# A change to a kernel

A Trainium2 kernel in Tile. Each change is traced through the code before it is run; then its result is given, and at the end why.

## The inputs

From the reference program:

~~~python
D_MODEL = 1024
BATCH = 1
SEQ = 2048
DEPTH = 1
GLA_HEADS = 4
GLA_DK = 64
GLA_DV = 128
GLA_QK_WIDTH = GLA_HEADS * GLA_DK
GLA_WIDTH = GLA_HEADS * GLA_DV
GATE_RANK = 16
GATE_NORMALIZER = 16.0
CHUNK = 64
CONV_WIDTH = D_MODEL // 2
CONV_GROUPS = 8
CONV_K = 3
MIX_WIDTH = GLA_WIDTH + CONV_WIDTH
D_FF = int(math.ceil(8 * D_MODEL / 3 / 256) * 256)
NORM_EPS = 1e-6
COL_Q = GLA_QK_WIDTH
COL_K = GLA_QK_WIDTH
COL_V = GLA_WIDTH
COL_G = GLA_WIDTH
COL_A = GATE_RANK
COL_CB = CONV_WIDTH
COL_CC = CONV_WIDTH
COL_CH = CONV_WIDTH
IN_COLS = COL_Q + COL_K + COL_V + COL_G + COL_A + COL_CB + COL_CC + COL_CH
kernel_name = "hymba_gla_shortconv_block"
_drawn_inputs = setup_inputs
def setup_inputs(seed: int = 0) -> dict:
    key = jax.random.key(seed)
    ks = jax.random.split(key, 16)
    f32 = jnp.float32
    n = lambda k, shape, scale: (jax.random.normal(k, shape, f32) * scale)
    return {
        "x": n(ks[0], (BATCH, SEQ, D_MODEL), 1.0),
        "norm1_g": 1.0 + n(ks[1], (DEPTH, D_MODEL), 0.02),
        "w_in": n(ks[2], (DEPTH, D_MODEL, IN_COLS), D_MODEL ** -0.5),
        "w_gate_up": n(ks[3], (DEPTH, GATE_RANK, GLA_QK_WIDTH), GATE_RANK ** -0.5),
        "b_gate": n(ks[4], (DEPTH, GLA_QK_WIDTH), 0.01),
        "gla_norm_g": 1.0 + n(ks[5], (DEPTH, GLA_DV), 0.02),
        "conv_w": n(ks[6], (DEPTH, CONV_K, CONV_WIDTH), CONV_K ** -0.5),
        "w_out": n(ks[7], (DEPTH, MIX_WIDTH, D_MODEL), MIX_WIDTH ** -0.5),
        "norm2_g": 1.0 + n(ks[8], (DEPTH, D_MODEL), 0.02),
        "w_ffn_gate": n(ks[9], (DEPTH, D_MODEL, D_FF), D_MODEL ** -0.5),
        "w_ffn_up": n(ks[10], (DEPTH, D_MODEL, D_FF), D_MODEL ** -0.5),
        "w_ffn_down": n(ks[11], (DEPTH, D_FF, D_MODEL), D_FF ** -0.5),
        "norm_f_g": 1.0 + n(ks[12], (D_MODEL,), 0.02),
    }
def setup_inputs(seed=0):
    import zlib
    import numpy as np
    out = dict(_drawn_inputs(seed))
    spreads = {}
    factors = {'b_gate': 8.0, 'gla_norm_g': 6.834, 'norm2_g': 4.98, 'norm_f_g': 2.887}
    for name, (base, spread) in spreads.items():
        noise = np.random.default_rng([zlib.crc32(name.encode()), seed]).standard_normal(out[name].shape)
        drawn = base * np.exp(spread * noise) if base else spread * noise
        out[name] = __import__('jax').numpy.asarray(drawn.astype(out[name].dtype))
    for name, factor in factors.items():
        out[name] = (out[name] * factor).astype(out[name].dtype)
    return out
~~~

## The kernel

This version passes the check below.

~~~python
from contextlib import ExitStack
from itertools import chain
import concourse.bass as bass
import concourse.tile as tile
from concourse import mybir
from concourse._compat import with_exitstack
from concourse.masks import make_identity
F32 = mybir.dt.float32
F32R = mybir.dt.float32r
U32 = mybir.dt.uint32
AF = mybir.ActivationFunctionType
ALU = mybir.AluOpType
PSUM = bass.MemoryType.PSUM
DRAM = bass.MemoryType.DRAM
P = 128
D = 1024
SEQ = 2048
PB = 512
NB = SEQ // PB
KD = D // P
PT = PB // P
HEADS = 4
DFF = 2816
NF = DFF // P
GROUPS = (0, 2, 5, 8)
LAST_GROUP = GROUPS[-1]
EPS = 1e-6
PRODUCTS = [
    ("A11", "B11"), ("S2", "T2"), ("S1", "T1"), ("S3", "T3"),
    ("A12", "B21"), ("A22", "T4"), ("S4", "B22"),
]
C_G1, C_G2, C_GF, C_BG, C_GN, C_CW = 0, 8, 16, 24, 26, 27
N_SMALL = 39
@with_exitstack
def tile_hymba_block(ctx, tc, x, xt, win, wa, wgu, wout, wffn, wdown, wdown_first, small, out):
    nc = tc.nc
    act, dve, pool, pe = nc.scalar, nc.vector, nc.gpsimd, nc.tensor
    def pool_of(name, bufs, **kw):
        return ctx.enter_context(tc.tile_pool(name=name, bufs=bufs, **kw))
    const = pool_of("const", 1)
    opp = pool_of("opp", 28)
    rawp = pool_of("rawp", 2)
    wqp = pool_of("wqp", 4)
    tp = pool_of("tp", 9)
    bx = pool_of("bx", 11)
    tiny = pool_of("tiny", 2)
    ps = pool_of("ps", 8, space=PSUM)
    dram = pool_of("dram", 1, space=DRAM)
    ident = const.tile([P, P], F32, name="ident")
    make_identity(nc, ident)
    ones = const.tile([P, P], F32, name="ones")
    dve.memset(ones[:], 1.0)
    mask = const.tile([P, 2, P], F32, name="mask")
    dve.memset(mask[:], 1.0)
    pool.affine_select(
        out=mask[:], in_=mask[:], compare_op=ALU.is_ge, fill=0.0, base=0,
        pattern=[[0, 2], [1, P]], channel_multiplier=-1,
    )
    one_t = ones[:, 0:1]
    sml = const.tile([P, N_SMALL], F32, name="sml")
    nc.sync.dma_start(sml[:], small)
    wgu_sb = const.tile([P, 256], F32, name="wgu_sb")
    wa_sb = const.tile([P, KD, 32], F32, name="wa_sb")
    scores = const.tile([P, HEADS, P], F32, name="scores")
    dve.memset(scores[:], 0.0)
    carry = const.tile([P, HEADS, P], F32, name="carry")
    dve.memset(carry[:], 0.0)
    state = [const.tile([P, P], F32, name=f"state{i}") for i in range(2)]
    halo = const.tile([P, 4, 2], F32, name="halo")
    dve.memset(halo[:], 0.0)
    def scratch(name, n):
        return [
            [dram.tile([P, PB], F32, name=f"{name}{b}_{i}") for i in range(n)] for b in range(NB)
        ]
    s_kq, s_d, s_v, s_g = scratch("sk", 4), scratch("sd", 2), scratch("sv", 4), scratch("sg", 4)
    s_mix, s_x1 = scratch("sm", 4), scratch("sx", KD)
    s_act = [
        [
            {
                n: dram.tile([P, PB], F32, name=f"sa{half}_{m}_{n}")
                for n in ("B11", "B12", "B21", "B22", "T1", "T2", "T3", "T4")
            }
            for m in range(NF // 2)
        ]
        for half in range(2)
    ]
    s_gla = [dram.tile([P, HEADS, PB], F32, name=f"sgla{b}") for b in range(NB)]
    s_rb = [dram.tile([P, PB], F32, name=f"srb{b}") for b in range(NB)]
    def col(c):
        return sml[:, c : c + 1]
    def bank(name="mm"):
        return ps.tile([P, PB], F32, name=name, tag="mm")
    def tt(name):
        return tp.tile([P, PB], F32, name=name, tag="t")
    def bt(name, shape=(P, PB)):
        return bx.tile(list(shape), F32, name=name, tag="b")
    def load(dst, src):
        return nc.sync.dma_start(dst, src)
    def store(dst, src):
        nc.scalar.dma_start(dst, src)
    last_hi, marks = [], [None]
    def split(src, hi, lo):
        last_hi[:] = [act.activation(hi, src, AF.Copy)]
        return dve.tensor_tensor(lo, src, hi.bitcast(F32), ALU.subtract)
    def rsqrt(y, v, l, y0):
        act.activation(l, v, AF.Ln)
        act.activation(y0, l, AF.Exp, scale=-0.5)
        dve.tensor_tensor(l, y0, y0, ALU.mult)
        dve.scalar_tensor_tensor(l, l, -0.5, v, ALU.mult, ALU.mult)
        dve.scalar_tensor_tensor(y, l, 1.5, y0, ALU.add, ALU.mult)
    def column_rstd(ssq, n):
        tot = bank("tot")
        pe.matmul(tot[:], ones[:], ssq[:], start=True, stop=True)
        finish_rstd(ssq, tot, n)
        return ssq
    def finish_rstd(v, tot, n):
        l, y0 = bt("l"), bt("y0")
        dve.tensor_scalar(v[:], tot[:], 1.0 / n, EPS, ALU.mult, ALU.add)
        rsqrt(v[:], v[:], l[:], y0[:])
    background = []
    pace = [0]
    def step():
        while background:
            try:
                next(background[0])
                return
            except StopIteration:
                background.pop(0)
    def tick():
        pace[0] += 1
        if pace[0] % 2 == 0:
            step()
    def drain_background(until=lambda: False):
        while background and not until():
            step()
    def split_op(src):
        o = opp.tile([P, 2, PB], F32R, name="op", tag="op")
        split(src, o[:, 0, :], o[:, 1, :])
        return o
    def no_operands():
        return {b: [] for _, b in PRODUCTS}
    def build(quad, ops, split_first=False):
        def put(n, src):
            ops[n].append(split_op(src[:]))
        def finish(k, t1, b12):
            b22 = quad(k + 4, 1)
            pool.tensor_tensor(t1[:], b22[:], t1[:], ALU.subtract)
            put("T2", t1)
            pool.tensor_tensor(b12[:], b22[:], b12[:], ALU.subtract)
            put("T3", b12)
            b21 = quad(k + 4, 0)
            put("B21", b21)
            pool.tensor_tensor(t1[:], t1[:], b21[:], ALU.subtract)
            put("T4", t1)
            put("B22", b22)
        if split_first:
            t1, b12 = [], []
            for k in range(4):
                t1.append(quad(k, 0))
                put("B11", t1[k])
            for k in range(4):
                b12.append(quad(k, 1))
                pool.tensor_tensor(t1[k][:], b12[k][:], t1[k][:], ALU.subtract)
                put("T1", t1[k])
            for k in range(4):
                finish(k, t1[k], b12[k])
            return
        for k in range(4):
            b11, b12 = quad(k, 0), quad(k, 1)
            t1 = bt("t1")
            put("B11", b11)
            pool.tensor_tensor(t1[:], b12[:], b11[:], ALU.subtract)
            put("T1", t1)
            finish(k, t1, b12)
    def build_first(quad, w, later):
        ops = {b: [] for _, b in PRODUCTS}
        h, o = {}, {}
        quarters = ("A11", "A12"), ("A21", "A22")
        los = []
        for j in range(2):
            for r in range(2):
                o[r, j] = bank()
            for k in range(KD):
                with ExitStack() as stack:
                    if len(los) > 1:
                        stack.enter_context(tc.issue_after(los[-2].ins))
                    h[k, j] = quad(k, j)
                x = opp.tile([P, 2, PB], F32R, name="op", tag="op")
                los.append(split(h[k, j][:], x[:, 0, :], x[:, 1, :]))
                if (j, k) == (0, 3):
                    rbs[1] = column_rstd(later, D)
                name = ("B11", "B12")[j] if k < 4 else ("B21", "B22")[j]
                ops.setdefault(name, []).append(x)
                c = slice(k % 4 * P, (k % 4 + 1) * P)
                for r in range(2):
                    q = w[quarters[r][k // 4]]
                    pe.matmul(o[r, j][:], q[:, 0, c], x[:, 0, :], start=k == 0, stop=False)
                    pe.matmul(o[r, j][:], q[:, 0, c], x[:, 1, :], start=False, stop=False)
                    pe.matmul(o[r, j][:], q[:, 1, c], x[:, 0, :], start=False, stop=k == KD - 1)
        for k in range(4):
            t1 = bt("t1")
            b11, b12, b21, b22 = h[k, 0], h[k, 1], h[k + 4, 0], h[k + 4, 1]
            for n, y, a, b in (
                ("T1", t1, b12, b11), ("T2", t1, b22, t1), ("T3", b12, b22, b12), ("T4", t1, t1, b21)
            ):
                pool.tensor_tensor(y[:], a[:], b[:], ALU.subtract)
                ops[n].append(split_op(y[:]))
        return ops, [(r, j, o[r, j], True) for j in range(2) for r in range(2)]
    def weight_quarter(src):
        n = src.shape[-1]
        h = wqp.tile([P, 2, PB], F32R, name="wq", tag="wq")[:, :, 0:n]
        split(src, h[:, 0, :], h[:, 1, :])
        return h
    def raw_weights(src):
        n = src.shape[-1]
        raw = rawp.tile([P, 4 * PB], F32, name="raw", tag="raw")[:, 0 : 4 * n]
        raw = raw.rearrange("p (a n) -> p a n", a=4)
        load(raw, src)
        return raw
    def unit_weights(src):
        raw = raw_weights(src)
        n = src.shape[-1]
        a11, a12, a22, a21 = [raw[:, i, :] for i in range(4)]
        s1 = rawp.tile([P, PB], F32, name="s1", tag="s1", bufs=1)[:, 0:n]
        w = {"A11": weight_quarter(a11)}
        pool.tensor_tensor(s1, a21, a22, ALU.add)
        pool.tensor_tensor(a21, a11, a21, ALU.subtract)
        pool.tensor_tensor(a11, s1, a11, ALU.subtract)
        w["S2"] = weight_quarter(a11)
        w["S1"] = weight_quarter(s1)
        w["S3"] = weight_quarter(a21)
        w["A12"] = weight_quarter(a12)
        w["A22"] = weight_quarter(a22)
        pool.tensor_tensor(a12, a12, a11, ALU.subtract)
        w["S4"] = weight_quarter(a12)
        return w
    def product_step(o, w, op, k, first):
        n = len(op)
        c = slice(k * P, (k + 1) * P)
        wh, wl = w[:, 0, c], w[:, 1, c]
        xh, xl = op[k][:, 0, :], op[k][:, 1, :]
        pe.matmul(o[:], wh, xh, start=first and k == 0, stop=False, skip_group_check=True)
        pe.matmul(o[:], wh, xl, start=False, stop=False, skip_group_check=True)
        return pe.matmul(o[:], wl, xh, start=False, stop=k == n - 1, skip_group_check=True)
    def unit(src, ops, wide=()):
        w = unit_weights(src)
        o = [None] * 7
        def mul(i, bank_of=None):
            if i in wide:
                return
            o[i] = bank() if bank_of is None else o[bank_of]
            n, m = PRODUCTS[i]
            for k in range(len(ops[m])):
                product_step(o[i], w[n], ops[m], k, bank_of is None)
            tick()
        for i in wide:
            o[i] = bank()
        for k in range(4 if wide else 0):
            for i in wide:
                n, m = PRODUCTS[i]
                product_step(o[i], w[n], ops[m], k, True)
            step()
        mul(0)
        p1 = tt("p1")
        act.activation(p1[:], o[0][:], AF.Copy)
        mul(1)
        u2 = tt("u2")
        marks.append(dve.tensor_tensor(u2[:], o[1][:], p1[:], ALU.add))
        mul(2)
        if wide:
            mul(3)
            dve.tensor_tensor(p1[:], u2[:], o[3][:], ALU.add)
        else:
            mul(3, 1)
            dve.tensor_tensor(p1[:], o[1][:], p1[:], ALU.add)
        c22 = tt("c22")
        dve.tensor_tensor(c22[:], o[2][:], p1[:], ALU.add)
        if wide:
            dve.tensor_tensor(u2[:], u2[:], o[2][:], ALU.add)
            mul(4)
            c11 = tt("c11")
            act.activation(c11[:], o[0][:], AF.Copy)
            dve.tensor_tensor(c11[:], o[4][:], c11[:], ALU.add)
        else:
            mul(4, 0)
            c11 = o[0]
        mul(5)
        dve.tensor_tensor(p1[:], p1[:], o[5][:], ALU.subtract)
        mul(6, None if wide else 2)
        dve.tensor_tensor(u2[:], u2[:], o[6 if wide else 2][:], ALU.add)
        return [(0, 0, c11, not wide), (1, 1, c22, False), (1, 0, p1, False), (0, 1, u2, False)]
    def settled(c, in_psum):
        if not in_psum:
            return c
        s = tt("c11")
        act.activation(s[:], c[:], AF.Copy)
        return s
    last_silu = []
    def silu(c, in_psum):
        s = tt("sg") if in_psum else c
        last_silu[:] = [act.activation(s[:], c[:], AF.Silu)]
        return s
    rbs = {}
    def row_stats(b):
        ssq = tiny.tile([P, PT, 2], F32, name="ssq", tag="ssq")
        for t in range(PT):
            for e in range(2):
                xn = bt("xn")
                r0 = b * PB + t * P
                load(xn[:], x[r0 : r0 + P, e * PB : (e + 1) * PB])
                act.activation(xn[:], xn[:], AF.Square, accum_out=ssq[:, t, e : e + 1])
            yield
        v, l, y0 = [tiny.tile([P, PT], F32, name=n, tag=n) for n in ("msq", "rl", "ry")]
        dve.tensor_tensor(v[:], ssq[:, :, 0], ssq[:, :, 1], ALU.add)
        dve.tensor_scalar(v[:], v[:], 1.0 / D, EPS, ALU.mult, ALU.add)
        rsqrt(v[:], v[:], l[:], y0[:])
        rb_ps = bank("rb_ps")
        for t in range(PT):
            rep = tiny.tile([P, P], F32, name="rep", tag="rep")
            dve.tensor_copy(rep[:], v[:, t : t + 1].to_broadcast([P, P]))
            pe.transpose(rb_ps[:, t * P : (t + 1) * P], rep[:], ident[:])
        rb = bt("rb2")
        act.activation(rb[:], rb_ps[:], AF.Copy)
        store(s_rb[b][:], rb[:])
    raws, first_weights, last_load = {}, {}, []
    def first_stats():
        for j in range(2):
            for k in range(KD):
                h = bt("h") if j else tt("h")
                raws[j, k] = h
                last_load[:] = [load(h[:], xt[j, :, k, :])]
            if j == 0:
                raw = raw_weights(win[0])
        ssq = [tiny.tile([P, PB], F32, name="rb2", tag="rb") for _ in range(2)]
        for j in range(2):
            for k in range(KD):
                if k == 0:
                    act.activation(ssq[j][:], raws[j, k][:], AF.Square)
                else:
                    q = opp.tile([P, 2, PB], F32, name="q", tag="op")
                    act.activation(q[:, 0, :], raws[j, k][:], AF.Square)
                    add = pool if j else dve
                    add.tensor_tensor(ssq[j][:], ssq[j][:], q[:, 0, :], ALU.add)
            if j == 0:
                rbs[0] = column_rstd(ssq[0], D)
                for n, i in (("A11", 0), ("A21", 3), ("A12", 1), ("A22", 2)):
                    first_weights[n] = weight_quarter(raw[:, i, :])
        return ssq[1]
    def scaled(src, g, rb, h=None):
        if h is None:
            h = bt("h")
            load(h[:], src)
        dve.scalar_tensor_tensor(h[:], h[:], g, rb[:], ALU.mult, ALU.mult)
        return h
    def build_h(half, later):
        a = [bank("a_ps") for _ in range(2)]
        for j in range(2):
            b = 2 * half + j
            if half:
                rbs[b] = tiny.tile([P, PB], F32, name="rb2", tag="rb")
                load(rbs[b][:], s_rb[b][:])
        def quad(k, j):
            h = scaled(
                xt[2 * half + j, :, k, :], col(C_G1 + k), rbs[2 * half + j],
                raws.get((2 * half + j, k)),
            )
            p0 = 32 * (k % 4)
            pe.matmul(
                a[j][p0 : p0 + 32, :], wa_sb[:, k, :], h[:], start=k < 4, stop=k >= 4,
                tile_position=(0, p0), skip_group_check=True,
            )
            return h
        first = None
        if half == 0:
            ops, first = build_first(quad, first_weights, later)
        else:
            ops = no_operands()
            build(quad, ops)
        a_sb = [bt("a_sb") for _ in range(2)]
        for j in range(2):
            act.activation(a_sb[j][:], a[j][:], AF.Copy)
            background.append(forget_gate(2 * half + j, a_sb[j]))
        return ops, first
    def forget_gate(b, a_sb):
        em, dn, el = [
            tiny.tile([P, 2, PT], F32, name=n, tag=n, bufs=4) for n in ("em", "dn", "el")
        ]
        for i in range(2):
            z = bank("z")
            pe.matmul(z[:], wgu_sb[:, i * P : (i + 1) * P], a_sb[:], start=True, stop=True)
            bg = col(C_BG + i)
            t1, t2 = bt("g1"), bt("g2")
            act.activation(t1[:], z[:], AF.Abs, bias=bg)
            dve.tensor_scalar(t2[:], z[:], bg, 0.0, ALU.add, ALU.min)
            act.activation(t1[:], t1[:], AF.Exp, scale=-1.0)
            act.activation(t1[:], t1[:], AF.Ln, bias=one_t)
            dve.tensor_tensor(t2[:], t2[:], t1[:], ALU.subtract)
            for t in range(PT):
                s = slice(t * P, (t + 1) * P)
                dve.tensor_tensor_scan(t1[:, s], ones[:], t2[:, s], 0.0, ALU.mult, ALU.add)
            bs = t1.rearrange("p (a b) -> p a b", b=P)
            dd = t2.rearrange("p (a b) -> p a b", b=P)
            act.activation(em[:, i, :], bs[:, :, 63], AF.Exp, scale=1.0 / 16.0)
            dve.tensor_tensor(dd, bs, bs[:, :, 63:64].to_broadcast([P, PT, P]), ALU.subtract)
            act.activation(el[:, i, :], dd[:, :, P - 1], AF.Exp, scale=1.0 / 16.0)
            dve.tensor_tensor(dn[:, i, :], em[:, i, :], el[:, i, :], ALU.mult)
            store(s_d[b][i][:], t2[:])
            yield
        decays[b] = em, dn, el
    def in_proj(half, ops, first):
        def units():
            for u in range(12):
                with ExitStack() as stack:
                    if half == 0 and u == 1:
                        stack.enter_context(tc.issue_after(last_load[0].ins))
                    yield first if u == 0 and first else unit(win[u], ops)
        units = units()
        for dst, i0 in ((s_kq, 0), (s_kq, 2), (s_v, 0), (s_v, 2)):
            for r, j, c, p in next(units):
                store(dst[2 * half + j][i0 + r][:], settled(c, p)[:])
        for i0 in (0, 2):
            for r, j, c, p in next(units):
                store(s_g[2 * half + j][i0 + r][:], silu(c, p)[:])
        background.append(gla_half(half))
        for i0 in (0, 2):
            cc = {(r, j): settled(c, p) for r, j, c, p in next(units)}
            ch = {(r, j): c for r, j, c, _ in next(units)}
            for r in range(2):
                i = i0 + r
                for j in range(2):
                    s = tp.tile([P, PB + 2], F32, name="u", tag="t")
                    dve.tensor_tensor(s[:, 2:], ch[r, j][:], cc[r, j][:], ALU.mult)
                    dve.tensor_copy(s[:, 0:2], halo[:, i, :])
                    dve.tensor_copy(halo[:, i, :], s[:, PB : PB + 2])
                    y = cc[r, j]
                    dve.tensor_scalar(y[:], s[:, 0:PB], col(C_CW + i), None, ALU.mult)
                    for n in (1, 2):
                        dve.scalar_tensor_tensor(
                            y[:], s[:, n : n + PB], col(C_CW + 4 * n + i), y[:], ALU.mult, ALU.add
                        )
            for r, j, c, _ in next(units):
                y = cc[r, j]
                dve.tensor_tensor(y[:], c[:], y[:], ALU.mult)
                store(s_mix[2 * half + j][i0 + r][:], y[:])
    def gla_half(half):
        chunks = [(b, t) for b in (2 * half, 2 * half + 1) for t in range(PT)]
        with tc.issue_after(last_silu[0].ins):
            tables = act.preload_act_table_set("natural_log_exp_and_others")
        with tc.issue_after(tables.ins):
            nxt = gla_load(*chunks[0])
        for n, (b, t) in enumerate(chunks):
            cur = nxt
            s = gla_scores(b, t, *cur)
            yield
            if n + 1 < len(chunks):
                nxt = gla_load(*chunks[n + 1])
            o = gla_outputs(b, t, *s)
            yield
            gla_finish(b, t, *o)
            done.add((b, t))
            yield
    decays = {}
    done = set()
    def gla_load(b, t):
        s = slice(t * P, (t + 1) * P)
        kq, e, vt, g = [bt(n, (P, 4, P)) for n in ("kq", "ee", "vt", "gt")]
        for dst, src in ((kq, s_kq[b]), (e[:, 2:4, :], s_d[b]), (vt, s_v[b]), (g, s_g[b])):
            for i, r in enumerate(src):
                load(dst[:, i, :], r[:, s])
        act.activation(e[:, 0:2, :], e[:, 2:4, :], AF.Exp, scale=-1.0 / 16.0)
        act.activation(e[:, 2:4, :], e[:, 2:4, :], AF.Exp, scale=1.0 / 16.0)
        dve.tensor_tensor(kq[:, 0:2, :], kq[:, 0:2, :], e[:, 0:2, :], ALU.mult)
        dve.scalar_tensor_tensor(
            kq[:, 2:4, :], kq[:, 2:4, :], 0.125, e[:, 2:4, :], ALU.mult, ALU.mult
        )
        return kq, e, vt, g
    def gla_scores(b, t, kq, kt, v, g):
        sc = [ps.tile([P, 2, P], F32, name="sc", tag="mm") for _ in range(2)]
        for i in range(2):
            for e in range(2):
                r = slice(64 * e, 64 * e + 64)
                pe.matmul(sc[e][:, i, :], kq[r, i, :], kq[r, 2 + i, :], start=True, stop=True)
        smv = scores.rearrange("p (i e) c -> p e i c", e=2)
        for e in range(2):
            dve.copy_predicated(smv[:, e], mask[:].bitcast(U32), sc[e][:])
        kt_ps = ps.tile([P, 2, P], F32, name="kt_ps", tag="mm")
        for i in range(2):
            pe.transpose(kt_ps[:, i, :], kq[:, i, :], ident[:])
        v_ps = ps.tile([P, HEADS, P], F32, name="v_ps", tag="mm")
        for h in range(HEADS):
            pe.transpose(v_ps[:, h, :], v[:, h, :], ident[:])
        act.activation(kt[:, 0:2, :], kt_ps[:], AF.Copy)
        act.activation(v[:], v_ps[:], AF.Copy)
        if b or t:
            em = decays[b][0]
            for h in range(HEADS):
                i, r = h // 2, slice(64 * (h % 2), 64 * (h % 2) + 64)
                act.activation(carry[r, h, :], state[i][r, :], AF.Copy, scale=em[r, i, t : t + 1])
        return kq, kt, v, g
    def gla_outputs(b, t, kq, kt, v, g):
        first = b == 0 and t == 0
        _, dn, el = decays[b]
        o = ps.tile([P, HEADS, P], F32, name="o_ps", tag="mm")
        for h in range(HEADS):
            pe.matmul(o[:, h, :], scores[:, h, :], v[:, h, :], start=True, stop=first)
            if not first:
                pe.matmul(o[:, h, :], kq[:, 2 + h // 2, :], carry[:, h, :], start=False, stop=True)
        if b < NB - 1 or t < PT - 1:
            kv = ps.tile([P, 2, P], F32, name="kv", tag="mm")
            for i in range(2):
                for e in range(2):
                    pe.matmul(
                        kv[64 * e : 64 * e + 64, i, :], kt[:, i, 64 * e : 64 * e + 64],
                        v[:, 2 * i + e, :], start=True, stop=True,
                    )
            for i in range(2):
                last = el[:, i, t : t + 1]
                if first:
                    dve.tensor_scalar(state[i][:], kv[:, i, :], last, None, ALU.mult)
                else:
                    kvs = tiny.tile([P, P], F32, name="kvs", tag="kvs")
                    dve.tensor_scalar(kvs[:], kv[:, i, :], last, None, ALU.mult)
                    dve.scalar_tensor_tensor(
                        state[i][:], state[i][:], dn[:, i, t : t + 1], kvs[:], ALU.mult, ALU.add
                    )
        ssq, l, y0 = [tiny.tile([P, HEADS], F32, name=n, tag=n) for n in ("hsq", "hl", "hy")]
        sq = tiny.tile([P, P], F32, name="sq", tag="rep")
        for h in range(HEADS):
            act.activation(sq[:], o[:, h, :], AF.Square, accum_out=ssq[:, h : h + 1])
        dve.tensor_scalar(ssq[:], ssq[:], 1.0 / P, EPS, ALU.mult, ALU.add)
        rsqrt(ssq[:], ssq[:], l[:], y0[:])
        osb = bt("osb", (P, HEADS, P))
        rs = ssq[:].rearrange("p (h c) -> p h c", c=1).to_broadcast([P, HEADS, P])
        dve.tensor_tensor(osb[:], o[:], rs, ALU.mult)
        return osb, g
    def gla_finish(b, t, osb, g):
        ot = ps.tile([P, HEADS, P], F32, name="ot", tag="mm")
        for h in range(HEADS):
            pe.transpose(ot[:, h, :], osb[:, h, :], ident[:])
        dve.scalar_tensor_tensor(osb[:], ot[:], col(C_GN), g[:], ALU.mult, ALU.mult)
        store(s_gla[b][:, :, t * P : (t + 1) * P], osb[:])
    def plain_weights(src, n):
        raw = rawp.tile([P, 4, PB], F32, name="raw", tag="raw")
        load(raw[:, 0:n, :], src)
        for i in range(n):
            h = weight_quarter(raw[:, i, :])
            for k in range(4):
                yield h[:, 0, k * P : (k + 1) * P], h[:, 1, k * P : (k + 1) * P]
    def sum_squares(ssq, y, first):
        if first:
            act.activation(ssq[:], y, AF.Square)
        else:
            q = tt("q")
            act.activation(q[:], y, AF.Square)
            pool.tensor_tensor(ssq[:], ssq[:], q[:], ALU.add)
    def build_mix(half):
        ops = []
        for k in range(KD):
            pair = []
            for j in range(2):
                b = 2 * half + j
                m = bt("m")
                load(m[:], s_gla[b][:, k, :] if k < HEADS else s_mix[b][k - HEADS][:])
                pair.append(split_op(m[:]))
            ops.append(pair)
        return ops
    def rb_later(ssq, b):
        for _ in range(4):
            yield
        rb = column_rstd(ssq, D)
        store(s_rb[b][:], rb[:])
        yield
    def out_proj(half, ops):
        ssq = [tiny.tile([P, PB], F32, name=f"ssx{j}", tag=f"ssx{j}", bufs=1) for j in range(2)]
        ws = chain.from_iterable(plain_weights(wout[u], 4) for u in range(4))
        for d0 in range(0, KD, 2):
            o = {(e, j): bank() for e in range(2) for j in range(2)}
            for k in range(KD):
                for e in range(2):
                    wh, wl = next(ws)
                    for j in range(2):
                        m = ops[k][j]
                        pe.matmul(o[e, j][:], wh, m[:, 0, :], start=k == 0, stop=False)
                        pe.matmul(o[e, j][:], wh, m[:, 1, :], start=False, stop=False)
                    for j in range(2):
                        pe.matmul(
                            o[e, j][:], wl, ops[k][j][:, 0, :], start=False, stop=k == KD - 1
                        )
                tick()
            for e in range(2):
                for j in range(2):
                    b, dt = 2 * half + j, d0 + e
                    y = tt("y")
                    load(y[:], xt[b, :, dt, :])
                    dve.tensor_tensor(y[:], y[:], o[e, j][:], ALU.add)
                    store(s_x1[b][dt][:], y[:])
                    sum_squares(ssq[j], y[:], dt == 0)
        for j in range(2):
            background.append(rb_later(ssq[j], 2 * half + j))
    def build_h2(half):
        rb = []
        for j in range(2):
            r = tiny.tile([P, PB], F32, name="rb2", tag="rb")
            load(r[:], s_rb[2 * half + j][:])
            rb.append(r)
        ops, before = no_operands(), marks[-3]
        def quad(k, j):
            with ExitStack() as stack:
                if before is not None:
                    stack.enter_context(tc.issue_after(before.ins))
                return scaled(s_x1[2 * half + j][k][:], col(C_G2 + k), rb[j])
        build(quad, ops, True)
        return ops
    def ffn_up(half, ops):
        for m in range(NF // 2):
            us = unit(wffn[2 * m], ops, range(7) if m == 0 else ())
            sg = {(r, j): silu(c, p) for r, j, c, p in us}
            for r, j, c, _ in unit(wffn[2 * m + 1], ops):
                s = sg[r, j]
                dve.tensor_tensor(s[:], c[:], s[:], ALU.mult)
            b11, b12, b21, b22 = [sg[r, j] for r in range(2) for j in range(2)]
            t1, t2, t3, t4 = [bt(n) for n in ("t1", "t2", "t3", "t4")]
            dst = s_act[half][m]
            for n, y in (("B11", b11), ("B21", b21), ("B22", b22), ("B12", b12)):
                if n != "B12" or half == 1 and m >= LAST_GROUP:
                    store(dst[n][:], y[:])
            for y, p, q in ((t1, b12, b11), (t2, b22, t1), (t3, b22, b12), (t4, t2, b21)):
                pool.tensor_tensor(y[:], p[:], q[:], ALU.subtract)
            background.insert(0, store_later(dst, zip(("T1", "T2", "T3", "T4"), (t1, t2, t3, t4))))
    def store_later(dst, values):
        for n, y in values:
            yield
            with tc.issue_after(last_hi[0].ins):
                store(dst[n][:], y[:])
    def act_op(half, m, n):
        a = bt("av")
        load(a[:], s_act[half][m][n][:])
        return split_op(a[:])
    def ffn_down(half):
        y = {}
        for u, m0 in enumerate(GROUPS):
            ms = range(m0, m0 + (3 if u else 2))
            last = m0 == LAST_GROUP
            if last:
                drain_background()
            ops = {n: [act_op(half, m, n) for m in ms] for _, n in PRODUCTS}
            if u == 0:
                for d in range(KD):
                    pair = opp.tile([P, 2, PB], F32, name="y", tag="op") if d < KD - 1 else None
                    for j in range(2):
                        y[d, j] = bt("y")[:] if pair is None else pair[:, j, :]
                        load(y[d, j], s_x1[2 * half + j][d][:])
            if last and half:
                ssq = [
                    tiny.tile([P, PB], F32, name=f"ssx{j}", tag=f"ssx{j}", bufs=1) for j in range(2)
                ]
            for d0 in range(0, KD, 2):
                src = wdown[4 * u - 4 + d0 // 2] if u else wdown_first[d0 // 2]
                if last and half and d0 == KD - 2:
                    last_unit(src, ops, [act_op(half, m, "B12") for m in ms], y, ssq)
                    break
                for r, j, c, p in unit(src, ops):
                    yy = y[d0 + r, j]
                    eng = dve if p or last and half and r != j else pool
                    eng.tensor_tensor(yy, c[:], yy, ALU.add)
                    if last and half:
                        sum_squares(ssq[j], yy, d0 == 0 and r == j)
                    elif last:
                        store(s_x1[2 * half + j][d0 + r][:], yy)
        if half == 0:
            background.append(finish_later(half))
    def finish_later(half):
        for j in range(2):
            ssq = tiny.tile([P, PB], F32, name="ssx0", tag="ssx0", bufs=1)
            for d in range(KD):
                y = bt("y")
                load(y[:], s_x1[2 * half + j][d][:])
                yield
                sum_squares(ssq, y[:], d == 0)
            yield
            rb = column_rstd(ssq, D)
            for d in range(KD):
                y = bt("y")
                load(y[:], s_x1[2 * half + j][d][:])
                yield
                dve.scalar_tensor_tensor(y[:], y[:], col(C_GF + d), rb[:], ALU.mult, ALU.mult)
                store(out[2 * half + j, :, d, :], y[:])
    def last_unit(src, ops, b12, y, ssq):
        raw = raw_weights(src)
        w = [weight_quarter(raw[:, i, :]) for i in (0, 1, 3, 2)]
        columns = (ops["B11"], ops["B21"]), (b12, ops["B22"])
        with tc.issue_after(last_hi[0].ins):
            act.preload_act_table_set("natural_log_exp_and_others")
        def norm(j, qs):
            tot = bank("tot")
            for i, q in enumerate(qs):
                pe.matmul(tot[:], ones[:], q[:], start=i == 0, stop=i == len(qs) - 1)
            finish_rstd(qs[0], tot, D)
        def scale(j, rb):
            for d in range(KD):
                yy = y[d, j]
                if d % 3 == 1:
                    act.activation(yy, yy, AF.Copy, scale=col(C_GF + d))
                    pool.tensor_tensor(yy, yy, rb[:], ALU.mult)
                else:
                    dve.scalar_tensor_tensor(
                        yy, yy, col(C_GF + d), rb[:], ALU.mult, ALU.mult
                    )
                load(out[2 + j, :, d, :], yy)
        qs = [ssq[:1], ssq[1:]]
        for j in range(2):
            for r in range(2):
                o = bank()
                with ExitStack() as stack:
                    if j or r:
                        stack.enter_context(tc.issue_after(done.ins))
                    for i in range(2):
                        for k in range(len(b12)):
                            done = product_step(o, w[2 * r + i], columns[j][i], k, i == 0)
                yy = y[KD - 2 + r, j]
                dve.tensor_tensor(yy, o[:], yy, ALU.add)
                q = tt("q")
                act.activation(q[:], yy, AF.Square)
                qs[j].append(q)
                if j and not r:
                    norm(0, qs[0])
        norm(1, qs[1])
        for j in range(2):
            scale(j, qs[j][0])
    act.preload_act_table_set("natural_log_exp_and_others")
    later = first_stats()
    load(wa_sb[:], wa)
    load(wgu_sb[:], wgu)
    for half in range(2):
        ops, first = build_h(half, later)
        if half == 0:
            background.extend([row_stats(2), row_stats(3)])
        in_proj(half, ops, first)
    for half in range(2):
        drain_background(lambda: (2 * half + 1, PT - 1) in done)
        out_proj(half, build_mix(half))
    for half in range(2):
        ffn_up(half, build_h2(half))
        ffn_down(half)
    drain_background()
_INS = ["x", "xt", "win", "wa", "wgu", "wout", "wffn", "wdown", "wdown_first", "small"]
_OUTS = [((NB, P, KD, PB), "float32")]
def _layout(i):
    import numpy as np
    c = np.ascontiguousarray
    x = np.asarray(i["x"])[0]
    w = np.asarray(i["w_in"])[0]
    q, k, v, g, a = 0, 256, 512, 1024, 1536
    cb, cc, ch = 1552, 2064, 2576
    def tiles(m, c0):
        return m[:, c0 : c0 + P].reshape(-1, P, P)
    def unit(m, c0, c1):
        t0, t1 = tiles(m, c0), tiles(m, c1)
        quads = [t0[:4], t0[4:], t1[4:], t1[:4]]
        return np.stack(quads).transpose(2, 0, 1, 3).reshape(P, 4, PB)
    win = [unit(w, s, s + P) for s in (k, q, v, v + 256, g, g + 256)]
    for i0 in (0, 256):
        win += [unit(w, s + i0, s + i0 + P) for s in (cc, ch, cb)]
    wa = np.zeros((P, KD, 32), w.dtype)
    wa[:, :, :16] = w[:, a : a + 16].reshape(KD, P, 16).transpose(1, 0, 2)
    wgu = np.zeros((4, 32, 256), w.dtype)
    wgu[:, :16] = np.asarray(i["w_gate_up"])[0]
    wg, wu = np.asarray(i["w_ffn_gate"])[0], np.asarray(i["w_ffn_up"])[0]
    ff = []
    for m in range(NF // 2):
        ff += [unit(s, 2 * m * P, (2 * m + 1) * P) for s in (wg, wu)]
    def stream(m, n, group):
        t = np.stack([tiles(m, d * P) for d in range(KD)])
        t = t.reshape(KD // group, group, -1, P, P).transpose(0, 2, 1, 3, 4).reshape(n, 16, P, P)
        return t.transpose(0, 2, 1, 3).reshape(n, P, 4, PB)
    wd = np.asarray(i["w_ffn_down"])[0]
    def down(m0, n):
        us = []
        for d0 in range(0, KD, 2):
            t0, t1 = [tiles(wd, (d0 + e) * P)[2 * m0 : 2 * (m0 + n)] for e in range(2)]
            us.append(np.stack([t0[0::2], t0[1::2], t1[1::2], t1[0::2]]))
        return np.stack(us).transpose(0, 3, 1, 2, 4).reshape(-1, P, 4, n * P)
    small = np.concatenate(
        [
            np.asarray(i["norm1_g"])[0].reshape(8, P),
            np.asarray(i["norm2_g"])[0].reshape(8, P),
            np.asarray(i["norm_f_g"]).reshape(8, P),
            np.asarray(i["b_gate"])[0].reshape(2, P),
            np.asarray(i["gla_norm_g"])[0].reshape(1, P),
            np.asarray(i["conv_w"])[0].reshape(12, P),
        ]
    ).T
    return {
        "x": c(x),
        "xt": c(x.reshape(NB, PB, KD, P).transpose(0, 3, 2, 1)),
        "win": c(np.stack(win)),
        "wa": wa,
        "wgu": wgu.reshape(P, 256),
        "wout": c(stream(np.asarray(i["w_out"])[0], 4, 2)),
        "wffn": c(np.stack(ff)),
        "wdown": c(np.concatenate([down(m0, 3) for m0 in (2, 5, 8)])),
        "wdown_first": c(down(0, 2)),
        "small": c(small),
    }
def kernel(**inputs):
    import numpy as _np
    import concourse.bacc as _bacc
    import concourse.tile as _tile
    from concourse import mybir as _mybir
    from concourse.bass_utils import run_bass_kernel_spmd as _run
    nc = _bacc.Bacc("TRN2", target_bir_lowering=False, num_devices=1)
    given = _layout(inputs)
    arrays, args = {}, []
    for name in _INS:
        a = given[name]
        arrays[f"in_{name}_dram"] = a
        args.append(
            nc.dram_tensor(
                f"in_{name}_dram", a.shape, _mybir.dt.from_np(a.dtype), kind="ExternalInput"
            ).ap()
        )
    for i, (shape, dtype) in enumerate(_OUTS):
        dt = _mybir.dt.from_np(_np.dtype(dtype))
        args.append(nc.dram_tensor(f"out_{i}_dram", shape, dt, kind="ExternalOutput").ap())
    with _tile.TileContext(nc, schedule_with_timeline_sim=True) as tc:
        tile_hymba_block(tc, *args)
    r = _run(nc, [arrays], core_ids=[0])
    o = r.results[0]["out_0_dram"]
    return o.transpose(0, 3, 2, 1).reshape(1, SEQ, D)
~~~

## The check

Each version is built for the chip and then run in the instruction-level simulator with its race detector on. The run must end, and the outputs must be finite and agree with the reference within bounds. A version can fail by a data race, a semaphore race, a deadlock, NaN or inf, wrong values, a read of memory that it has not written, or a refusal by the build. The simulator fills memory that was never written with NaN and refuses most reads of bytes that still belong to an earlier tile. Tile gives a tile its slot at its first write; tiles of one tag take their slots in the order in which the code first writes them, while other ready work may be reordered; a deadlock over slots is found when the kernel is built.

## Change 1, to the kernel above

~~~diff
--- before.py
+++ after.py
@@ -42,15 +42,18 @@
     rawp = pool_of("rawp", 2)
     wqp = pool_of("wqp", 4)
     tp = pool_of("tp", 9)
-    bx = pool_of("bx", 11)
     tiny = pool_of("tiny", 2)
     ps = pool_of("ps", 8, space=PSUM)
     dram = pool_of("dram", 1, space=DRAM)
-    ident = const.tile([P, P], F32, name="ident")
+    mixing = ExitStack()
+    mixer = mixing.enter_context(tc.tile_pool(name="mixer", bufs=1))
+    mtiny = mixing.enter_context(tc.tile_pool(name="mtiny", bufs=2))
+    bx = [mixing.enter_context(tc.tile_pool(name="bx", bufs=11)), None]
+    ident = mixer.tile([P, P], F32, name="ident")
     make_identity(nc, ident)
     ones = const.tile([P, P], F32, name="ones")
     dve.memset(ones[:], 1.0)
-    mask = const.tile([P, 2, P], F32, name="mask")
+    mask = mixer.tile([P, 2, P], F32, name="mask")
     dve.memset(mask[:], 1.0)
     pool.affine_select(
         out=mask[:], in_=mask[:], compare_op=ALU.is_ge, fill=0.0, base=0,
@@ -59,14 +62,14 @@
     one_t = ones[:, 0:1]
     sml = const.tile([P, N_SMALL], F32, name="sml")
     nc.sync.dma_start(sml[:], small)
-    wgu_sb = const.tile([P, 256], F32, name="wgu_sb")
-    wa_sb = const.tile([P, KD, 32], F32, name="wa_sb")
-    scores = const.tile([P, HEADS, P], F32, name="scores")
+    wgu_sb = mixer.tile([P, 256], F32, name="wgu_sb")
+    wa_sb = mixer.tile([P, KD, 32], F32, name="wa_sb")
+    scores = mixer.tile([P, HEADS, P], F32, name="scores")
     dve.memset(scores[:], 0.0)
-    carry = const.tile([P, HEADS, P], F32, name="carry")
+    carry = mixer.tile([P, HEADS, P], F32, name="carry")
     dve.memset(carry[:], 0.0)
-    state = [const.tile([P, P], F32, name=f"state{i}") for i in range(2)]
-    halo = const.tile([P, 4, 2], F32, name="halo")
+    state = [mixer.tile([P, P], F32, name=f"state{i}") for i in range(2)]
+    halo = mixer.tile([P, 4, 2], F32, name="halo")
     dve.memset(halo[:], 0.0)
     def scratch(name, n):
         return [
@@ -77,7 +80,7 @@
     s_act = [
         [
             {
-                n: dram.tile([P, PB], F32, name=f"sa{half}_{m}_{n}")
+                n: dram.tile([P, 2, PB], F32, name=f"sa{half}_{m}_{n}")
                 for n in ("B11", "B12", "B21", "B22", "T1", "T2", "T3", "T4")
             }
             for m in range(NF // 2)
@@ -93,12 +96,12 @@
     def tt(name):
         return tp.tile([P, PB], F32, name=name, tag="t")
     def bt(name, shape=(P, PB)):
-        return bx.tile(list(shape), F32, name=name, tag="b")
+        return bx[0].tile(list(shape), F32, name=name, tag="b")
     def load(dst, src):
         return nc.sync.dma_start(dst, src)
     def store(dst, src):
         nc.scalar.dma_start(dst, src)
-    last_hi, marks = [], [None]
+    last_hi, marks, raw_loads = [], [None], []
     def split(src, hi, lo):
         last_hi[:] = [act.activation(hi, src, AF.Copy)]
         return dve.tensor_tensor(lo, src, hi.bitcast(F32), ALU.subtract)
@@ -215,7 +218,7 @@
         n = src.shape[-1]
         raw = rawp.tile([P, 4 * PB], F32, name="raw", tag="raw")[:, 0 : 4 * n]
         raw = raw.rearrange("p (a n) -> p a n", a=4)
-        load(raw, src)
+        raw_loads.append(load(raw, src))
         return raw
     def unit_weights(src):
         raw = raw_weights(src)
@@ -302,7 +305,7 @@
         return s
     rbs = {}
     def row_stats(b):
-        ssq = tiny.tile([P, PT, 2], F32, name="ssq", tag="ssq")
+        ssq = mtiny.tile([P, PT, 2], F32, name="ssq", tag="ssq")
         for t in range(PT):
             for e in range(2):
                 xn = bt("xn")
@@ -310,13 +313,13 @@
                 load(xn[:], x[r0 : r0 + P, e * PB : (e + 1) * PB])
                 act.activation(xn[:], xn[:], AF.Square, accum_out=ssq[:, t, e : e + 1])
             yield
-        v, l, y0 = [tiny.tile([P, PT], F32, name=n, tag=n) for n in ("msq", "rl", "ry")]
+        v, l, y0 = [mtiny.tile([P, PT], F32, name=n, tag=n) for n in ("msq", "rl", "ry")]
         dve.tensor_tensor(v[:], ssq[:, :, 0], ssq[:, :, 1], ALU.add)
         dve.tensor_scalar(v[:], v[:], 1.0 / D, EPS, ALU.mult, ALU.add)
         rsqrt(v[:], v[:], l[:], y0[:])
         rb_ps = bank("rb_ps")
         for t in range(PT):
-            rep = tiny.tile([P, P], F32, name="rep", tag="rep")
+            rep = mtiny.tile([P, P], F32, name="rep", tag="rep")
             dve.tensor_copy(rep[:], v[:, t : t + 1].to_broadcast([P, P]))
             pe.transpose(rb_ps[:, t * P : (t + 1) * P], rep[:], ident[:])
         rb = bt("rb2")
@@ -383,7 +386,7 @@
         return ops, first
     def forget_gate(b, a_sb):
         em, dn, el = [
-            tiny.tile([P, 2, PT], F32, name=n, tag=n, bufs=4) for n in ("em", "dn", "el")
+            mtiny.tile([P, 2, PT], F32, name=n, tag=n, bufs=4) for n in ("em", "dn", "el")
         ]
         for i in range(2):
             z = bank("z")
@@ -518,13 +521,13 @@
                 if first:
                     dve.tensor_scalar(state[i][:], kv[:, i, :], last, None, ALU.mult)
                 else:
-                    kvs = tiny.tile([P, P], F32, name="kvs", tag="kvs")
+                    kvs = mtiny.tile([P, P], F32, name="kvs", tag="kvs")
                     dve.tensor_scalar(kvs[:], kv[:, i, :], last, None, ALU.mult)
                     dve.scalar_tensor_tensor(
                         state[i][:], state[i][:], dn[:, i, t : t + 1], kvs[:], ALU.mult, ALU.add
                     )
-        ssq, l, y0 = [tiny.tile([P, HEADS], F32, name=n, tag=n) for n in ("hsq", "hl", "hy")]
-        sq = tiny.tile([P, P], F32, name="sq", tag="rep")
+        ssq, l, y0 = [mtiny.tile([P, HEADS], F32, name=n, tag=n) for n in ("hsq", "hl", "hy")]
+        sq = mtiny.tile([P, P], F32, name="sq", tag="rep")
         for h in range(HEADS):
             act.activation(sq[:], o[:, h, :], AF.Square, accum_out=ssq[:, h : h + 1])
         dve.tensor_scalar(ssq[:], ssq[:], 1.0 / P, EPS, ALU.mult, ALU.add)
@@ -603,9 +606,10 @@
             r = tiny.tile([P, PB], F32, name="rb2", tag="rb")
             load(r[:], s_rb[2 * half + j][:])
             rb.append(r)
-        ops, before = no_operands(), marks[-3]
+        ops, before, loads = no_operands(), marks[-3], raw_loads[-2]
         def quad(k, j):
             with ExitStack() as stack:
+                stack.enter_context(tc.issue_after(loads.ins))
                 if before is not None:
                     stack.enter_context(tc.issue_after(before.ins))
                 return scaled(s_x1[2 * half + j][k][:], col(C_G2 + k), rb[j])
@@ -620,22 +624,23 @@
                 dve.tensor_tensor(s[:], c[:], s[:], ALU.mult)
             b11, b12, b21, b22 = [sg[r, j] for r in range(2) for j in range(2)]
             t1, t2, t3, t4 = [bt(n) for n in ("t1", "t2", "t3", "t4")]
-            dst = s_act[half][m]
-            for n, y in (("B11", b11), ("B21", b21), ("B22", b22), ("B12", b12)):
-                if n != "B12" or half == 1 and m >= LAST_GROUP:
-                    store(dst[n][:], y[:])
             for y, p, q in ((t1, b12, b11), (t2, b22, t1), (t3, b22, b12), (t4, t2, b21)):
                 pool.tensor_tensor(y[:], p[:], q[:], ALU.subtract)
-            background.insert(0, store_later(dst, zip(("T1", "T2", "T3", "T4"), (t1, t2, t3, t4))))
-    def store_later(dst, values):
+            values = [("B11", b11), ("B21", b21), ("B22", b22)]
+            if half == 1 and m >= LAST_GROUP:
+                values.append(("B12", b12))
+            values += [("T1", t1), ("T2", t2), ("T3", t3), ("T4", t4)]
+            background.insert(0, split_later(s_act[half][m], values))
+    def split_later(dst, values):
         for n, y in values:
             yield
-            with tc.issue_after(last_hi[0].ins):
-                store(dst[n][:], y[:])
+            o = bx[1].tile([P, 2, PB], F32R, name="so", tag="so")
+            split(y[:], o[:, 0, :], o[:, 1, :])
+            store(dst[n][:], o[:].bitcast(F32))
     def act_op(half, m, n):
-        a = bt("av")
-        load(a[:], s_act[half][m][n][:])
-        return split_op(a[:])
+        o = opp.tile([P, 2, PB], F32R, name="op", tag="op")
+        load(o[:].bitcast(F32), s_act[half][m][n][:])
+        return o
     def ffn_down(half):
         y = {}
         for u, m0 in enumerate(GROUPS):
@@ -649,7 +654,8 @@
                     pair = opp.tile([P, 2, PB], F32, name="y", tag="op") if d < KD - 1 else None
                     for j in range(2):
                         y[d, j] = bt("y")[:] if pair is None else pair[:, j, :]
-                        load(y[d, j], s_x1[2 * half + j][d][:])
+                        with tc.issue_after(raw_loads[-1].ins):
+                            load(y[d, j], s_x1[2 * half + j][d][:])
             if last and half:
                 ssq = [
                     tiny.tile([P, PB], F32, name=f"ssx{j}", tag=f"ssx{j}", bufs=1) for j in range(2)
@@ -739,6 +745,11 @@
     for half in range(2):
         drain_background(lambda: (2 * half + 1, PT - 1) in done)
         out_proj(half, build_mix(half))
+    mixing.close()
+    bx[:] = [
+        ctx.enter_context(tc.tile_pool(name=n, bufs=bufs, reuse_waits="tile"))
+        for n, bufs in (("fx", 11), ("fo", 3))
+    ]
     for half in range(2):
         ffn_up(half, build_h2(half))
         ffn_down(half)
~~~

### Trace

1. Hunks in order.
   - `bx` becomes a list. `mixer`, `mtiny` and the 11-slot `bx` pool sit on the `mixing` stack; `ident`, `mask`, `wgu_sb`, `wa_sb`, `scores`, `carry`, `state` and `halo` move to `mixer`.
   - `s_act` DRAM tiles grow to [P, 2, PB]; `bt` uses `bx[0]`; `raw_loads` records the raw weight loads.
   - Small tags `ssq`, `msq`, `rl`, `ry`, `rep`, `em`, `dn`, `el`, `kvs`, `hsq`, `hl`, `hy` move to `mtiny`.
   - `build_h2` adds an edge to `raw_loads[-2]`.
   - `ffn_up` no longer stores B11, B21 and B22 at once; `split_later` takes seven or eight values, splits each into tag `so` and stores it.
   - `act_op` loads a ready pair into tag `op`; the `y` loads get an edge to `raw_loads[-1]`.
   - After `out_proj`, `mixing.close()` runs and `fx` (11) and `fo` (3) open.

2. Does anything use a closed pool's tile? `ident`, `mask`, `scores`, `carry` and `state` serve only `row_stats` and the `gla_*` functions. `drain_background(lambda: (2 * half + 1, PT - 1) in done)` ends chunk (3,3) before the close, and `out_proj(1)` gives 32 ticks, 16 steps, for the generator tail and `rb_later(0)` and `(1)`. Pending at the close are `rb_later(2)` and `(3)`; they use `ones` in `const`, `ssx` tags in `tiny`, and `bt`, which by then reads the new `bx[0]`. This closes.

3. Space, in bytes per partition. `ones` 512 + `sml` 160 = 672; `opp` 28 × 4096 = 114688; `rawp` 16384 + 2048 = 18432; `wqp` 16384; `tp` 9 × 2080 = 18720; `tiny` 4 × 2048 = 8192. The sum is 177088. First phase adds `mixer` 8736, `mtiny` 2880, `bx` 22528: 211232. Second phase adds 22528 + 12288: 211904. Against about 212,800 (the Trainium skill's SBUF page gives about 208 KiB usable) about 900 bytes remain.

4. Operands. `load(o[:].bitcast(F32), ...)` is F32 to F32 on the sync queue, so no DMA cast. The bits in DRAM are the hi and lo that `split` wrote as F32R. Shapes are [P, 2, PB] on both sides. Values would equal the earlier ones. Whether the builder wants an F32R writer in front of an F32R matmul is not shown by the printed lines.

5. How many values does `split_later` get through before the next `m`? From m = 1 on, `unit` calls `tick()` after each of 7 products, so the two units of an `m` give 14 ticks, and `pace[0] % 2 == 0` makes that 7 steps. The generator is `for n, y in values: yield`, then the split. Step 1 reaches the first yield; steps 2 to 7 perform B11, B21, B22, T1, T2, T3. T4 is left. The old generator had four values and ended on its fifth step, inside the seven.

6. Who serves the remaining T4? `background.insert(0, split_later(...))` puts the next generator in front, and `step()` runs only `background[0]`. That one is not exhausted in its seven steps either. The wide unit's four extra `step()` calls occur for m = 0, before any insertion. So after m = 1 T4(0) is outstanding; while m = 5 writes its tiles, T4(0) to T4(4) are; while m = 10 writes, T4(0) to T4(9), ten tiles.

7. Effect on tag `b` in `fx`, 11 slots. Each `m` first-writes t1, t2, t3, t4, and a slot is freed only after all its readers.
   - m = 7: 7 left over + 4 = 11, full.
   - m = 8: 8 + t1, t2, t3 = 11. t4 waits, but t1 can go after t2's write and the T1 split, which the scheduler may advance. No cycle yet.
   - m = 9: 9 + t1, t2 = 11. t3 takes t1's slot after its split; t4 can take t3's slot after the T3 split. Still possible.
   - m = 10: 10 + t1 = 11. t2 needs a slot. `(t2, b22, t1)` makes t2's own write a reader of t1, so t1 cannot be freed first.

8. Can reordering advance one of the ten T4 splits at m = 10? Each writes a fresh `so` tile. The code writes `so` for `split_later(10)` entirely (B11 ... T2 ... T4) before it returns to T4(9), T4(8) and the rest, because generator 10 is in front. Tiles of one tag are first written in code order, so T4(9)'s `so` follows T2(10)'s `so`. T2(10)'s split reads t2(10). Thus t2(10) waits for a slot held by some T4(m), that release waits for T4(m)'s split, and that split waits behind T2(10)'s, which waits for t2(10). Three `fo` slots do not alter the order. The cycle holds on every schedule, and `range(NF // 2)` does reach m = 10 in half 0.

9. A second consequence: `ffn_down(0)` starts with `ops = {n: [act_op(half, m, n) for m in ms] ...}` for m = 0 and 1. Its load of `s_act[0][0]["T4"]` is traced before the store of T4(0), which still sits in the background; `drain_background()` comes only at the last group. That is a read of a DRAM tile before any write. It would appear in the run, or at tracing if the tracer checks it; the printed lines do not show such a check.

10. Remaining places. `tp` with 9 slots now holds b11, b21, b22 until steps 2 to 4, beside p1, u2, c22, which is tight but is released through the early splits. The added edges point to earlier sync-queue loads: `raw_loads[-2]` and `raw_loads[-1]` exist by then, and each is traced before its dependents, so they add no backward edge. `rb_later(3)` may wait behind the T4 generators but is reached by the last group's drain, before `build_h2(1)`.

11. Weighing. The slot cycle at t2(10) is certain on every schedule and is met while the kernel is built. The premature T4 read is equally certain in the code but is a simulator event, unless tracing objects earlier. The forecast is a deadlock over slots, with the unwritten read as the alternative.

Verdict before the run: it deadlocks (chance of passing: 4 in 100).

### Result

The version deadlocked.

~~~text
DeadlockException: Deadlock detected!
Tile t2_10352 (needed by I-10356, InstTensorTensor from kernel.py::628) is waiting for a slot of tag 'b' of pool 'fx' (bufs=11); all of that tag's slots are held by t1_10351, t4_10063, t4_7444, t4_7735, t4_8026, t4_8317, t4_8608, t4_8899, t4_9190, t4_9481, t4_9772.
Tile raw_11205 (needed by I-11206, InstDMACopy from kernel.py::101) is waiting for a slot of tag 'raw' (without tag= or offset=, a tile's tag is its name) of pool 'rawp' (bufs=2); all of that tag's slots are held by raw_10989, raw_11097.
Tile wq_11001 (needed by I-11002, InstActivation from kernel.py::106) is waiting for a slot of tag 'wq' (without tag= or offset=, a tile's tag is its name) of pool 'wqp' (bufs=4); all of that tag's slots are held by wq_10902, wq_10906, wq_10992, wq_10998.
Tile s1_11099 (needed by I-11103, InstTensorTensor from kernel.py::229) is waiting for a slot of tag 's1' (without tag= or offset=, a tile's tag is its name) of pool 'rawp' (bufs=1); all of that tag's slots are held by s1_10991.
If the tiles on a line above must be live at the same time, raise bufs= for their tag or give some of them another tag.
  line 836, in kernel: with _tile.TileContext(nc, schedule_with_timeline_sim=True) as tc:
~~~

## Trying a fix

Steps 5 to 8 found it: t2_10352 is t2 of m = 10, t1_10351 its t1, and the ten t4 tiles from t4_7444 to t4_10063 fill fx's 11 slots. A repair must trace T4 within seven steps, which also cures step 9's early read.

~~~diff
--- before.py
+++ after.py
@@ -634,8 +634,8 @@
     def split_later(dst, values):
         for n, y in values:
-            yield
             o = bx[1].tile([P, 2, PB], F32R, name="so", tag="so")
             split(y[:], o[:, 0, :], o[:, 1, :])
             store(dst[n][:], o[:].bitcast(F32))
+            yield
     def act_op(half, m, n):
         o = opp.tile([P, 2, PB], F32R, name="op", tag="op")
~~~

Seven steps now trace seven values, so T4 is written before the next t1 and before `ffn_down` reads it. In half 1, m = 8 and 9 have eight values and leave two T4 splits; with four new tiles and one `finish_later` tile that is 7 of 11 slots, and the last group's drain precedes their reads. The main remaining risks are the F32 load in front of F32R matmuls and the closed pools' reuse, neither yet reached by a run. Chance of passing: 77 in 100.

The patched version passed the check.

The run confirms that the order of `yield` was the fault and that F32R loads and reused pool space pass this check; the patched version was not run on a chip. The patch cures the fault and keeps the whole change, with each split one step earlier. "A repair must trace T4 within seven steps" is too strong: in half 1, m = 8 and 9 still leave T4 over, and draining the old generator before `background.insert` would serve too.

## Why change 1 failed

The case turns on two rules: a slot of a tag stays held until its tile's last reader has run, and, as the check says, tiles of one tag are first written in the order in which the code writes them. A split left in an unfinished generator therefore keeps its source tile and also queues behind the `so` tiles of every newer generator that is inserted in front. Before the change `store_later` also yielded first, but with four values it finished inside the steps between two insertions, and its stores needed no new tile.

On a chip. The build stops while the instructions are being ordered, so no program exists and nothing reaches a chip.

The trace in hindsight. The forecast was right, and steps 5 to 8 decided it. The message names the waiting tile and the holders of the slots; the `so` order comes from the code. The second fault, of step 9, is absent from the patched version, where the seventh step stores T4 for m = 0 and 1. Its doubt about a check at tracing is settled: the message comes from the `TileContext` line and includes later tiles, so tracing went past those loads; how the simulator would have met them was not run. The patched version also settles step 4's open doubt on loading F32R operands by DMA for this check, and it bears out step 3, that the space fits.

To carry over. When a paced background generator is given more values, count the steps between two insertions against the values served, including a leading `yield`. If newer generators are inserted in front, add up the tiles that the unfinished ones keep over the whole loop and compare with `bufs`.
